# A change to a kernel

A Trainium2 kernel in Tile. Each change is traced through the code before it is run; then its result is given, and at the end why.

## The inputs

From the reference program:

~~~python
D_MODEL = 1024
BATCH = 1
SEQ = 512
DEPTH = 2
GRID_W = 64
CTX_LEN = 256
HEAD_DIM = 64
N_HEADS = D_MODEL // HEAD_DIM
HEADS_A = N_HEADS // 2
HEADS_B = N_HEADS - HEADS_A
GQA_GROUP = 4
KV_A = HEADS_A // GQA_GROUP
KV_B = HEADS_B // GQA_GROUP
WINDOW = 128
Q_BLOCK = 128
HEADS_C = D_MODEL // (2 * HEAD_DIM)
FFN_HIDDEN = ((8 * D_MODEL // 3 + 255) // 256) * 256
ROPE_THETA = 10000.0
EPS = 1e-6
NEG_INF = -1e30
N_EVEN = (DEPTH + 1) // 2
N_ODD = DEPTH // 2
EVEN_IN = (HEADS_A + 2 * KV_A + HEADS_B + 2 * KV_B) * HEAD_DIM
EVEN_OUT = (HEADS_A + HEADS_B) * HEAD_DIM
ODD_IN = 3 * 2 * HEADS_C * HEAD_DIM
ODD_OUT = HEADS_C * 2 * HEAD_DIM
kernel_name = "hybrid_dit_window_axial_diff_prefix"
_drawn_inputs = setup_inputs
def setup_inputs(seed: int = 0) -> dict:
    key = jax.random.key(seed)
    ks = jax.random.split(key, 26)
    f32 = jnp.float32
    def nrm(k, shape, s):
        return jax.random.normal(k, shape, f32) * s
    def gain(k, shape):
        return 1.0 + 0.02 * jax.random.normal(k, shape, f32)
    D, F, d = D_MODEL, FFN_HIDDEN, HEAD_DIM
    return {
        "x": nrm(ks[0], (BATCH, SEQ, D), 1.0),
        "c": nrm(ks[1], (BATCH, D), 1.0),
        "ctx": nrm(ks[2], (BATCH, CTX_LEN, D), 1.0),
        "c_ctx": nrm(ks[3], (D,), 1.0),
        "mod_w": nrm(ks[4], (DEPTH, D, 6 * D), 0.5 * D ** -0.5),
        "mod_b": nrm(ks[5], (DEPTH, 6 * D), 0.02),
        "norm_mix_w": gain(ks[6], (DEPTH, D)),
        "norm_ffn_w": gain(ks[7], (DEPTH, D)),
        "ev_w_in": nrm(ks[8], (N_EVEN, D, EVEN_IN), D ** -0.5),
        "ev_w_out": nrm(ks[9], (N_EVEN, EVEN_OUT, D), EVEN_OUT ** -0.5),
        "ev_qn_a": gain(ks[10], (N_EVEN, d)),
        "ev_kn_a": gain(ks[11], (N_EVEN, d)),
        "ev_qn_b": gain(ks[12], (N_EVEN, d)),
        "ev_kn_b": gain(ks[13], (N_EVEN, d)),
        "ev_sink_a": nrm(ks[14], (N_EVEN, HEADS_A), 0.5),
        "od_w_in": nrm(ks[15], (N_ODD, D, ODD_IN), D ** -0.5),
        "od_w_out": nrm(ks[16], (N_ODD, ODD_OUT, D), ODD_OUT ** -0.5),
        "od_qn": gain(ks[17], (N_ODD, d)),
        "od_kn": gain(ks[18], (N_ODD, d)),
        "od_lq1": nrm(ks[19], (N_ODD, d), 0.1),
        "od_lk1": nrm(ks[20], (N_ODD, d), 0.1),
        "od_lq2": nrm(ks[21], (N_ODD, d), 0.1),
        "od_lk2": nrm(ks[22], (N_ODD, d), 0.1),
        "od_subln": gain(ks[23], (N_ODD, 2 * d)),
        "ffn_w_in": nrm(ks[24], (DEPTH, D, 2 * F), D ** -0.5),
        "ffn_w_out": nrm(ks[25], (DEPTH, F, D), F ** -0.5),
    }
def setup_inputs(seed=0):
    import zlib
    import numpy as np
    out = dict(_drawn_inputs(seed))
    spreads = {}
    factors = {'norm_mix_w': 8.0,
     'norm_ffn_w': 6.625,
     'ev_qn_a': 8.0,
     'ev_kn_a': 8.0,
     'ev_qn_b': 8.0,
     'ev_kn_b': 8.0,
     'ev_sink_a': 8.0,
     'od_qn': 8.0,
     'od_kn': 8.0,
     'od_lq1': 8.0,
     'od_lk1': 8.0,
     'od_lq2': 37.516,
     'od_lk2': 8.0,
     'od_subln': 197.35}
    for name, (base, spread) in spreads.items():
        noise = np.random.default_rng([zlib.crc32(name.encode()), seed]).standard_normal(out[name].shape)
        drawn = base * np.exp(spread * noise) if base else spread * noise
        out[name] = __import__('jax').numpy.asarray(drawn.astype(out[name].dtype))
    for name, factor in factors.items():
        out[name] = (out[name] * factor).astype(out[name].dtype)
    return out
~~~

## The kernel

This version passes the check below. Parts that the changes do not touch are left out, as marked.

~~~python
import math
from contextlib import ExitStack, contextmanager
import numpy as np
import concourse.bass as bass
import concourse.tile as tile
from concourse import mybir
from concourse._compat import with_exitstack
F32 = mybir.dt.float32
F32R = mybir.dt.float32r
BF16 = mybir.dt.bfloat16
AF = mybir.ActivationFunctionType
ALU = mybir.AluOpType
AX = mybir.AxisListType
AP = bass.AP
P = 128
D = 1024
KT = D // P
SEQ = 512
CTX = 256
NT = (SEQ + CTX) // P
NTX = SEQ // P
TOK = SEQ + CTX
HD = 64
FFN = 2816
NF = FFN // P
# ... lines 26 to 29 left out
CTX_FIRST = (4, 5, 0, 1, 2, 3)
# ... lines 31 to 38 left out
    step, n = dims[-1]
# ... lines 40 to 46 left out
def backbone(es: ExitStack, tc: tile.TileContext, x, c, ctx, c_ctx, mod_w, mod_b, norm_mix_w, norm_ffn_w,
# ... lines 48 to 51 left out
    PSUM = bass.MemoryType.PSUM
    cp = es.enter_context(tc.tile_pool(name="cp", bufs=1))
    keep = es.enter_context(tc.tile_pool(name="keep", bufs=1))
    small = es.enter_context(tc.tile_pool(name="small", bufs=6))
    dram = es.enter_context(tc.tile_pool(name="dram", bufs=1, space=bass.MemoryType.DRAM))
    p_1 = es.enter_context(tc.tile_pool(name="p_1", bufs=1, space=PSUM))
    p_sc = None
    turn = {"acc": 0, "tr": 0, "sum": 0}
    def phase_pool(name, side="left", **kw):
        return tc.tile_pool(name=name, bufs=1, side=side, reuse_waits="tile", **kw)
    class Pool:
        def __init__(self, name, side="left", **kw):
            self.cm = phase_pool(name, side, **kw)
            self.pool = self.cm.__enter__()
        def close(self):
            self.cm.__exit__(None, None, None)
    def raw_tile(shape, name):
        return keep.tile(shape, F32, name=name, tag="raw", bufs=2)
    def acc_tile(name, n=512, one=None):
        if one is None:
            one = turn["acc"] = 1 - turn["acc"]
        return p_1.tile([P, 512], F32, name=name, tag=f"acc{one}")[:, :n]
    def z_tile(name, shape):
        return acc_tile(name).rearrange("p (k c) -> p k c", c=P)
    def tr_tile(name, shape, dt=F32, one=None):
        if one is None:
            one = turn["tr"] = 1 - turn["tr"]
        return p_1.tile(shape, dt, name=name, tag=f"tr{one}")
    @contextmanager
    def behind(*names):
        with ExitStack() as st:
            for name in names:
                if name in turn:
                    st.enter_context(tc.issue_after(turn[name].ins))
            yield
    def f32(ap):
        return ap.bitcast(F32)
# ... lines 89 to 91 left out
    rows = start.pool.tile([48, P], F32, name="rows")
# ... lines 93 to 106 left out
    nc.scalar.copy(maskb, mk)
    neghalf = cp.tile([P, 8], F32, name="neghalf")
    nc.gpsimd.memset(neghalf, -0.5)
    nc.scalar.activation(rows[0:16, :], rows[0:16, :], AF.Silu)
    pcol = tr_tile("pcol", [P, 48])
    nc.tensor.transpose(pcol, rows, ident[0:48, 0:48])
    cols = cp.tile([P, 48], F32, name="cols")
    nc.vector.tensor_copy(cols, pcol)
    pb = tr_tile("pb", [P, 96])
    nc.tensor.transpose(pb, brows, ident[0:96, 0:96])
    bcol = cp.tile([P, 2, 6, KT], F32, name="bcol")
    nc.vector.tensor_copy(bcol.rearrange("p l j k -> p (l j k)"), pb)
    s_pad = cp.tile([P, KT, 32], F32, name="s_pad")
    nc.gpsimd.memset(s_pad, 0.0)
    nc.vector.tensor_copy(s_pad[:, :, 0:2], cols[:, 0:16].rearrange("p (i k) -> p k i", i=2))
    sel2 = cst[:, C_S2:C_S2 + 2]
    def rsqrt(ss, n, inv, tag):
        r = small.tile([P, n], F32, name="rs_" + tag, tag="rs_" + tag)
        nc.gpsimd.tensor_scalar(r, ss, inv, EPS, ALU.mult, ALU.add)
        nc.gpsimd.tensor_tensor(r, r, neghalf[:, :n], ALU.pow)
# ... lines 127 to 133 stand in the diff
            wide.pool.tile([P, 1024], F32, name="mod", tag="sc", bufs=2)[:, :width]
        kp = KT // pieces
        for pc in range(pieces):
            w = new_tile([P, kp, width], "modw")
            nc.sync.dma_start(
                w, mod_w[l, pc * kp * P:(pc + 1) * kp * P, c0:c0 + width].rearrange("(j p) n -> p j n", p=P))
            for a in range(kp):
                k = pc * kp + a
                j = k % 4
                nc.tensor.matmul(ps[32 * j:32 * j + 32, :], s_pad[:, k, :], w[:, a, :],
# ... lines 144 to 196 stand in the diff
        if part in (1, 4):
            f = 0 if part == 1 else 1
            w0 = 16 + 16 * f + 8 * l
            nc.vector.scalar_tensor_tensor(aff[l][:, f, k0:k1, 0:streams], mc, 1.0,
                                           bc(cols[:, w0 + k0:w0 + k1], 2, streams), ALU.add, ALU.mult)
    gmem = {}
    def gate_mem(l, part, i, bank=None):
        ps = tr_tile("gps", [KT, P]) if bank is None else p_1.tile([KT, P], F32, name="gps", tag=bank)
        nc.tensor.transpose(ps, modc[l][:, part, :, i], ident)
        row = small.tile([KT, P], F32, name="grow", tag="grow", bufs=2)
        nc.vector.tensor_copy(row, ps)
        mem = gmem[l, part, i] = dram.tile([KT, P], F32, name="gmem", tag=f"gmem{l}{part}{i}")
        nc.sync.dma_start(mem, row)
    def gate_row(l, part, i, pool):
        if (l, part, i) not in gmem:
            gate_mem(l, part, i)
        g = pool.tile([P, D], F32, name=f"g{i}", tag=f"g{i}")
        with tc.issue_after(turn["load"].ins):
            nc.sync.dma_start(g, dram_rows(gmem[l, part, i].rearrange("k p -> (k p)")))
        return g
    hT = [[keep.tile([P, KT, SEQ], F32R, name=f"hT{j}", tag=f"hT{j}"), None] for j in range(2)]
    def ctx_room(shape, dtype, name):
        return [keep.tile(shape, dtype, name=f"{name}{j}", tag=f"hTc{j}") for j in range(2)]
    def open_ctx():
# ... lines 221 to 227 left out
    def norm_steps(t, xt, l, f, pool, tags=(("nh", 2), ("nhc", 2)), room=None, bank=tr_tile, to=None):
# ... lines 229 to 238 left out
        for g in range(2):
# ... lines 240 to 243 left out
            for k in range(4):
                kk = 4 * g + k
# ... lines 246 to 250 left out
            hi, lo = (to(j, g) if to else tile_T(j, t)[:, ks] for j in range(2))
# ... lines 252 to 257 left out
    def unit(pool, views, shape, bufs, name, sub=None, new_tile=raw_tile):
        raw = new_tile(shape, name + "r")
        for dst, src in views(raw):
            turn["load"] = nc.sync.dma_start(dst, src)
        p_hi, p_lo = pool if isinstance(pool, tuple) else (pool, pool)
        hi = p_hi.tile(shape, F32R, name=name + "h", tag="whi", bufs=bufs)
        lo = p_lo.tile(shape, F32R, name=name + "l", tag="wlo", bufs=bufs)
        nc.scalar.copy(hi, raw)
        (sub or nc.vector).tensor_sub(lo, raw, f32(hi))
        return hi, lo
# ... lines 268 to 331 left out
        parts = [p for p in ((0, 0, nq), (1, nq, nk)) if p[2]]
# ... lines 333 to 344 left out
    def project(ps, t, ws, c0, c1, ks=range(KT)):
# ... lines 346 to 352 left out
    def residual(xt, ps, g, n, pool=None, eng=nc.vector, rb=2):
        tmp = ps if pool is None else pool.tile([P, 512], F32, name="rtmp", tag="rtmp", bufs=rb)
# ... lines 355 to 357 left out
        hi = pool.tile(shape, F32R, name=tag + "h", tag=tag + "h", bufs=bufs)
        lo = pool.tile(shape, F32R, name=tag + "l", tag=tag + "l", bufs=bufs)
        turn[tag] = nc.scalar.copy(hi, src), nc.vector.tensor_sub(lo, src, f32(hi))
        return hi, lo
    def weights0(b, wp, sub, new_tile=raw_tile):
# ... lines 363 to 366 left out
            def views(raw, u=u):
                for c0, c1, s in ((0, 256, qc), (256, 320, kc), (320, 384, vc)):
                    yield raw[:, :, c0:c1], ev_w_in[0, u * 256:(u + 1) * 256, s:s + c1 - c0].rearrange(
                        "(j p) n -> p j n", p=P)
# ... lines 371 to 432 left out
        P4 = mp.tile([P, 4, TOK], F32, name="Pt", tag="Pt", bufs=2)
# ... lines 434 to 505 left out
            def views(raw, u=u):
                for j in range(3):
                    yield raw[:, :, j * P:(j + 1) * P], od_w_in[
                        0, u * 256:(u + 1) * 256, j * D + h * P:j * D + (h + 1) * P].rearrange(
                        "(j p) n -> p j n", p=P)
# ... lines 511 to 515 left out
        banks = {}
# ... lines 517 to 605 left out
        nc.scalar.activation(oc, av, AF.Copy, scale=rc[:, 0:1])
# ... lines 607 to 611 left out
    def out_units(wp, w_out, subs=(nc.gpsimd,), rooms=(raw_tile,)):
        ws = []
        for k in range(KT):
            def views(raw, k=k):
                yield raw, w_out[0, k * P:(k + 1) * P, :]
            ws.append(unit(wp, views, [P, D], 8, "wo", subs[k % len(subs)], rooms[k % len(rooms)]))
        return ws
    class OutProj:
# ... lines 620 to 623 left out
        def operand(self, t):
# ... lines 625 to 627 left out
            if self.l == 0:
                nc.scalar.copy(ohi, self.o_t[t])
                nc.gpsimd.tensor_sub(olo, self.o_t[t], f32(ohi))
                return
            for q in range(2):
                pt = tr_tile("opt", [P, 4, P])
                for k in range(4):
                    kk = 4 * q + k
                    nc.tensor.transpose(pt[:, k, :], self.o_t[t][:, kk * P:(kk + 1) * P], ident)
                nc.scalar.copy(ohi[:, 4 * q:4 * q + 4], pt)
                nc.vector.tensor_sub(olo[:, 4 * q:4 * q + 4], pt, f32(ohi[:, 4 * q:4 * q + 4]))
        def sums(self, t, bank=None, pool=None, add=nc.vector):
            ohi, olo = tile_T(0, t), tile_T(1, t)
            for n in range(2):
                ps = acc_tile("ops", one=bank)
                for k in range(KT):
                    a, b = (z[:, n * 512:(n + 1) * 512] for z in self.ws[k])
                    nc.tensor.matmul(ps, ohi[:, k, :], a, start=k == 0, stop=False)
                    nc.tensor.matmul(ps, ohi[:, k, :], b, start=False, stop=False)
                    nc.tensor.matmul(ps, olo[:, k, :], a, start=False, stop=k == KT - 1)
                residual(self.xs[t], ps, self.g[0 if t < NTX else 1], n, pool, add, 1)
# ... lines 649 to 661 stand in the diff
            i = QUARTERS.index(name) % 2
            if not i:
                wide.append(raw_tile([P, 2, 4, P], "wr"))
            return wide[-1][:, i]
        return first_raw
    def gate_up_blocks(l, N, H, order, first_raw, next_raw, ring, ahead, early, tmp, deep, hid, singles, z, after, done=None):
        raw, sums, ops, psum, tmps = {}, {}, {}, {}, {}
        def uses(f, p):
            return p[:2] if p in plain else PRODUCTS[p][0]
        plain = [w + th for w in QUARTERS for th in "12"]
        steps = [s for s in order if not callable(s)]
        last = {(f, uses(f, p)): i for i, (f, p) in enumerate(steps)}
        need = list(dict.fromkeys((f, uses(f, p)) for f, p in steps))
        loaded = 0
        def load(f):
            nonlocal loaded
            while loaded <= min(f, NF - 1):
                for name in QUARTERS:
                    c0 = loaded * P + (FFN if name[0] == "U" else 0)
                    u = int(name[1]) - 1
                    w = raw[loaded, name] = (first_raw if loaded == 0 else next_raw)(name)
                    turn["load"] = nc.sync.dma_start(
                        w, ffn_w_in[l, u * 512:(u + 1) * 512, c0:c0 + P].rearrange("(j p) n -> p j n", p=P))
                loaded += 1
        def source(n):
            if n >= len(need):
                return
            f, name = need[n]
            load(f)
# ... lines 691 to 695 left out
            else:
                w = tr_tile("ws", [P, 4, P])
                a, b, op = {"S1": ((f, "U1"), (f, "U2"), ALU.add), "S2": ((f, "S1"), (f, "G1"), ALU.subtract),
                            "S4": ((f, "G2"), (f, "S2"), ALU.subtract)}[name]
                nc.vector.tensor_tensor(w, raw[a], raw[b], op)
            raw[f, name] = w
        def operand(n):
            source(n + 1)
            if n < len(need):
                w = raw[need[n]]
                hi, lo = early[n] if n < len(early) else (
                    ring.tile([P, 4, P], F32R, name=name, tag=name, bufs=ahead) for name in ("wbh", "wbl"))
                nc.scalar.copy(hi, w)
                ops[need[n]] = hi, lo
            if n:
                f, name = need[n - 1]
                hi, lo = ops[need[n - 1]]
                (nc.gpsimd if name == "G2" else nc.vector).tensor_sub(lo, raw[need[n - 1]], f32(hi))
                if name == "U2":
                    load(f + 2)
        def bank(f, i):
            if (f, i) not in psum:
                b = i if isinstance(i, int) else i[0]
                psum[f, i] = z("pz") if b == 2 else singles.pool.tile([P, 512], F32, name=f"p{b}", tag=f"p{b}", bufs=2)
            return psum[f, i]
        def product(f, p):
            whi, wlo = ops[f, uses(f, p)]
            if p in plain:
                b, th = f"B{p[1:]}", int(p[2]) - 1
                ps = bank(f, (int(p[0] == "U"), th))[:, :N]
                first, final = p[1] == "1", p[1] == "2"
            else:
                _, b, i = PRODUCTS[p]
                ps = bank(f, i)[:, :N]
                first, final = p in ("P1", "P2", "P5"), p in ("P2", "P3", "P4")
            for k in range(4):
                for q, (w, h) in enumerate(((whi, 0), (whi, 1), (wlo, 0))):
                    nc.tensor.matmul(ps, w[:, k, :], H[b][h][:, k, :], start=first and k == 0 and q == 0,
# ... lines 734 to 740 stand in the diff
                if (f, "cg") not in tmps:
                    tmps[f, "cg"] = tmp.tile([P, 2 * N], F32, name="cg", tag="cg", bufs=deep)
                return tmps[f, "cg"]
            if p == "P1":
                copied("s1")
            elif p == "P5":
                copied("s5")
            elif p == "P6":
                copied("s2")
            elif p in ("P2", "P3"):
                a, s = (0, "s1") if p == "P2" else (1, "s2")
                nc.vector.tensor_add(gates()[:, a * N:(a + 1) * N], ps, tmps[f, s])
                if p == "P3":
                    nc.scalar.activation(gates(), gates(), AF.Silu)
            elif p == "P7":
                tmps[f, "c2"] = bank(f, 0)[:, N:2 * N] if N <= 256 else small_tile()
                nc.vector.tensor_add(tmps[f, "c2"], ps, tmps[f, "s5"])
            elif p == "P4":
# ... lines 759 to 773 stand in the diff
            with behind(*((after,) if n >= len(early) else ())):
                operand(n)
            n += 1
        for s in order:
            if callable(s):
                s()
                continue
            product(*s)
            for _ in range(2 if i > 2 else 0):
                if n <= len(need) and (n < len(early) + ahead or last[need[n - ahead]] <= i):
                    operand(n)
                    n += 1
            i += 1
    def split_into(to, src):
# ... lines 788 to 821 stand in the diff
                nc.tensor.matmul(ps, hh, b, start=False, stop=False)
# ... lines 823 to 835 stand in the diff
                done(t, n)
    def way_out1(xs, hidr, pool, places_w, places_h):
        banks = [p_1.tile([P, 512], F32, name="dps", tag=tag) for tag in ("tr0", "tr1", "acc0", "acc1")]
        banks += [singles.pool.tile([P, 512], F32, name="dps", tag=tag, bufs=2) for tag in ("p0", "p0", "p1", "p1")]
        places = [(t, n) for t in range(NTX) for n in range(2)]
        held = 4
        ready = {}
        def ready_hid(f):
            def views(raw):
                yield raw, ffn_w_out[1, f * P:(f + 1) * P, :]
            if f < len(places_w):
                raw = raw_tile([P, D], "wdr")
                turn["load"] = nc.sync.dma_start(raw, ffn_w_out[1, f * P:(f + 1) * P, :])
                w, h = places_w[f], places_h[f]
                split_into(w, raw.rearrange("p (k c) -> p k c", k=4))
                split_into(h, hidr[f].rearrange("p (k c) -> p k c", k=2))
            else:
                w = [z.rearrange("p (k c) -> p k c", k=4) for z in unit(pool, views, [P, D], 5, "wd")]
                h = [pool.tile([P, 2, SEQ // 2], F32R, name=name, tag=name, bufs=5) for name in ("hdh", "hdl")]
                split_into(h, hidr[f].rearrange("p (k c) -> p k c", k=2))
            ready[f] = h, w
        def sums(f, i):
            (t, n), ps = places[i], banks[i]
            hh, hl = (z[:, t // 2, t % 2 * P:(t % 2 + 1) * P] for z in ready[f][0])
            a, b = (z[:, 2 * n:2 * n + 2, :] for z in ready[f][1])
            nc.tensor.matmul(ps, hh, a, start=f == 0, stop=False)
            nc.tensor.matmul(ps, hh, b, start=False, stop=False)
            nc.tensor.matmul(ps, hl, a, start=False, stop=f == NF - 1)
# ... lines 864 to 875 left out
    class Pairs:
# ... lines 877 to 884 left out
        def step(self):
# ... lines 886 to 907 left out
        return start.pool.tile(shape, F32, name=name, tag="mw", bufs=6)
    def start_mod(n):
        for part in range(2):
            mod_chunk(0, part, n, raw_tile if n == 3 and part == 0 else start_tile, start.pool, f"acc{part}", p_sc)
    p_sc = Pool("p_sc0", space=PSUM)
    wp = Pool("mw0", "right")
    xs = {t: load_x(t) for t in CTX_FIRST[:2]}
# ... lines 915 to 921 left out
        nc.scalar.activation(h, xs[t], AF.Square, accum_out=ss)
# ... lines 923 to 953 left out
    for _ in proj:
# ... lines 955 to 957 left out
    for b in range(4):
        order = CTX_FIRST if b < 3 else tuple(range(NT))
# ... lines 960 to 967 left out
        if b == 3:
# ... lines 969 to 971 left out
            wp = Pool("w0", "right")
            opa = Pool("opa", "right")
            xs = [None] * NT
# ... lines 975 to 977 left out
        for t in order:
            for hp in range(2):
# ... lines 980 to 985 left out
                if b == 3 and hp == 0 and t == 3:
                    room = [z[:, 0] for z in ctx_room([P, 1, KT, P], F32, "nroom")]
# ... lines 988 to 998 left out
                if proj:
                    with tc.high_priority(60):
                        next(proj)
            for _ in range(MODS0[b] if t % 2 or not proj else 0):
                if mods:
                    mod_chunk(*mods.pop(0), raw_tile, at.pool, "acc0")
        if b == 1:
            for i in range(2):
                gate_mem(0, 2, i)
# ... lines 1008 to 1011 left out
    for t in (4, 5):
        oproj.sums(t)
    odd.close()
    at.close()
    half = TOK // 2
    nh_tiles = half // P
    blk = Pool("blk0")
    rawh = Pool("rawh0")
# ... lines 1020 to 1026 stand in the diff
        h = wide[:, :D].rearrange("p (k c) -> p k c", c=P)
        c0 = (t - nh_tiles) * P
        norms[t] = norm_steps(t, xs[t], 0, 1, None, room=(h, [z[:, :, c0:c0 + P] for z in rh]),
                              bank=tr_tile if t < NT - 1 else z_tile, to=lambda j, g, c0=c0: b2[g][j][:, :, c0:c0 + P])
        with tc.high_priority(300):
            if t < NT - 1:
                for _ in norms[t]:
                    pass
            else:
                next(norms[t])
    opa.close()
    wp.close()
    p_sc.close()
    singles = Pool("singles0", space=PSUM)
    blkt = Pool("blkt0", "right")
# ... lines 1042 to 1058 stand in the diff
            split_into(H["T1"], t1)
            nc.vector.tensor_sub(b22, b22, t1)
            split_into(H["T2"], b22)
            split_into(H["T3"], b12)
    def last_difference():
        h21, l21 = (f32(z) for z in H["B21"])
        b22 = rh[1]
        with tc.high_priority(300):
            nc.vector.tensor_sub(b22, h21, b22)
            nc.vector.tensor_add(b22, b22, l21)
            split_into(H["T4"], b22)
        rawh.close()
# ... lines 1071 to 1119 stand in the diff
            def call():
                with tc.high_priority(300):
                    for _ in late_norms[t]:
                        pass
            return call
        def done0(t, n):
            if n == 0:
                return
            if t < NTX:
                nc.sync.dma_start(out[0, t * P:(t + 1) * P, :], xs[t])
            late_norms[t] = norm_steps(t, xs[t], 1, 0, out0.pool, (("nh", 2), ("nhc", 1)))
# ... lines 1131 to 1142 stand in the diff
                pass
# ... lines 1144 to 1154 stand in the diff
    subln = at.pool.tile([P, P], F32, name="subln")
    nc.sync.dma_start(subln, dram_rows(od_subln[0]))
    nc.vector.tensor_scalar(subln, subln, 1.0 - LAM_INIT, None, ALU.mult)
    nlam = neg_lambda(at.pool)
    states = [Pool(f"state{i}") for i in range(3)]
    state = [None] * 8
    late = []
    def stream():
        for h in range(8):
            proj = in_proj1(h, tabs, wp.pool, states[(7 - h) % 3].pool, wh, at.pool, late)
            state[h] = next(proj)
            yield from proj
    tiles = stream()
    emitted = 0
    def emit(n):
        nonlocal emitted
        while emitted < min(n, 8 * NT):
            next(tiles)
            emitted += 1
    emit(NT)
    o_t = [keep.tile([P, D], F32, name=f"o{t}", tag="xo", bufs=6) for t in range(NTX)]
    xs = [None] * NTX
    for h in range(8):
# ... lines 1178 to 1186 stand in the diff
                wp = Pool("w1", "right")
                opa = Pool("opa", "right")
                ws = out_units(wp.pool, od_w_out, (nc.gpsimd, nc.vector), (raw_tile, raw_tile, lambda shape, name:
                               opa.pool.tile(shape, F32, name=name, tag="wor", bufs=1)))
                oproj = OutProj(1, ws, o_t, xs, opa.pool)
            if h == 7 and 0 < t <= 3:
                oproj.operand(t - 1)
                with tc.high_priority(-1000):
                    oproj.sums(t - 1, 0, opa.pool, nc.gpsimd)
            emit((h + 1) * NT + 2 + (2, 3, 5, 6)[t])
    att.flush()
    for t in range(3, NTX):
        oproj.operand(t)
        oproj.sums(t)
    states[0].close()
    at.close()
    low = Pool("hid_low")
    hidr = {}
    def slot(name, pool, shape=(P, 4, SEQ), dtype=F32):
        return pool.pool.tile(list(shape), dtype, name=name, tag="hid", bufs=3)
    nc.scalar.activation(small.tile([P, 1], F32, name="nss", tag="nss"), neghalf[:, 0:1], AF.Silu)
    rh = [slot(f"rawh{kh}", low) for kh in range(2)]
    first = [slot("first0", low, (P, 4, 4, P), F32R)]
    nh = ctx_room([P, 2, KT, P], F32, "nroom")
    norms = []
    for t in range(NTX):
        norms.append(norm_steps(t, xs[t], 1, 1, None, room=(nh[t // 2][:, t % 2], [z[:, :, t * P:(t + 1) * P] for z in rh]),
                                bank=tr_tile if t < 3 else z_tile))
# ... lines 1215 to 1221 left out
    singles = Pool("singles1", space=PSUM)
    high = Pool("hid_high")
    first.append(slot("first1", high, (P, 4, 4, P), F32R))
    ring = Pool("ring1")
    hop = Pool("hop1")
    tmp = Pool("tmp1")
    half = SEQ // 2
# ... lines 1229 to 1235 left out
    H = {f"B{kh + 1}{th + 1}": [cut(z, kh, th) for z in whole] for kh in range(2) for th in range(2)}
    H |= {"T1": t1, "T2": [z[:, 0:4, :] for z in tc2], "T3": [z[:, 4:8, :] for z in tc2], "T4": H["B12"]}
    b11, b12, b21, b22 = (z[:, :, half * th:half * (th + 1)] for z in rh for th in range(2))
    def differences():
# ... lines 1240 to 1247 left out
    def last_difference():
# ... lines 1249 to 1254 left out
    early = [(z[:, 2 * j], z[:, 2 * j + 1]) for z in first for j in range(2)]
    first_raw = raw_quarters()
    def next_raw(name):
        return ring.pool.tile([P, 4, P], F32, name="wr", tag="wr", bufs=8)
# ... lines 1259 to 1307 left out
    arrays, args = {}, []
# ... lines 1309 to 1312 left out
    for i, (shape, dtype) in enumerate(_OUTS):
# ... lines 1314 to 1320 left out
~~~

## The check

Each version is built for the chip and then run in the instruction-level simulator with its race detector on. The run must end, and the outputs must be finite and agree with the reference within bounds. A version can fail by a data race, a semaphore race, a deadlock, NaN or inf, wrong values, a read of memory that it has not written, or a refusal by the build. The simulator fills memory that was never written with NaN and refuses most reads of bytes that still belong to an earlier tile. Tile gives a tile its slot at its first write; tiles of one tag take their slots in the order in which the code first writes them, while other ready work may be reordered; a deadlock over slots is found when the kernel is built.

## Change 1, to the kernel above

~~~diff
--- before.py
+++ after.py
@@ -127,7 +127,7 @@
         return r
     modc = [cp.tile([P, 6, KT, 2], F32, name=f"modc{l}") for l in range(2)]
     aff = [cp.tile([P, 2, KT, 2], F32, name=f"aff{l}") for l in range(2)]
-    def mod_chunk(l, part, n, new_tile, pool, bank, wide=None, room=("modr", 1)):
+    def mod_steps(l, part, n, new_tile, pool, bank, wide=None, room=("modr", 1)):
         width, pieces = 256, 2
         c0 = part * D + n * width
         ps = p_1.tile([P, width], F32, name="mod", tag=bank) if wide is None else \
@@ -144,53 +144,84 @@
                                  start=k < 4, stop=k >= 4, tile_position=(0, 32 * j))
         r = pool.tile([P, width], F32, name="modr", tag=room[0], bufs=room[1])
         nc.scalar.copy(r, ps)
+        yield
         nb = width // P
         k0, k1 = n * nb, (n + 1) * nb
         pc2 = p_1.tile([P, nb, 2], F32, name="modcol", tag=bank)
         for b in range(nb):
             nc.tensor.matmul(pc2[:, b, :], r[:, b * P:(b + 1) * P], sel2, start=True, stop=True)
         add_mod(l, part, k0, k1, pc2, 2)
-    def mods_by_pool(chunks, pool, bank=None):
+    def mod_chunk(*args, **kw):
+        for _ in mod_steps(*args, **kw):
+            pass
+    def mod_stream(groups, pool, bank):
         width = 256
+        pieces = [(g, c, pc) for g in groups for c in g for pc in range(2)]
+        accs, raws, full, rows = {}, [], [], []
         def bank_tile(name, shape):
-            return tr_tile(name, shape) if bank is None else p_1.tile(shape, F32, name=name, tag=bank)
-        all_accs = []
-        for l, part, n, streams in chunks:
-            c0 = part * D + n * width
-            accs = [pool.tile([P, width], F32, name="ma", tag="ma", bufs=4) for _ in range(streams)]
-            for pc in range(2):
-                w = pool.tile([P, 4, width], F32, name="modw", tag="mw", bufs=2)
-                nc.sync.dma_start(
-                    w, mod_w[l, pc * 4 * P:(pc + 1) * 4 * P, c0:c0 + width].rearrange("(j p) n -> p j n", p=P))
-                for i, acc in reversed(list(enumerate(accs))):
-                    pr = pool.tile([P, 4, width], F32, name="modp", tag="mp", bufs=1) if i else w
+            one = bank()
+            return tr_tile(name, shape) if one is None else p_1.tile(shape, F32, name=name, tag=one)
+        def load(g, c, pc):
+            l, part, n, streams = c
+            w = pool.tile([P, 4, width], F32, name="modw", tag="mw", bufs=3)
+            nc.sync.dma_start(w, mod_w[l, pc * 4 * P:(pc + 1) * 4 * P, part * D + n * width:
+                                       part * D + (n + 1) * width].rearrange("(j p) n -> p j n", p=P))
+            raws.append((g, c, pc, w))
+        def products(g, c, pc, w):
+            streams = c[3]
+            if not pc:
+                accs[c] = [pool.tile([P, width], F32, name="ma", tag="ma", bufs=6) for _ in range(streams)]
+            for i, acc in enumerate(accs[c]):
+                scale = [cols[:, 8 * i + 4 * pc + k:8 * i + 4 * pc + k + 1] for k in range(4)]
+                if i == 0 and (streams == 2 or c[2] % 2 == 0):
                     for k in range(4):
-                        kk = 8 * i + 4 * pc + k
-                        nc.scalar.activation(pr[:, k], w[:, k], AF.Copy, scale=cols[:, kk:kk + 1])
-                    nc.gpsimd.tensor_add(pr[:, 0:2], pr[:, 0:2], pr[:, 2:4])
-                    if pc == 0:
-                        nc.gpsimd.tensor_add(acc, pr[:, 0], pr[:, 1])
-                    else:
-                        nc.gpsimd.tensor_add(pr[:, 0], pr[:, 0], pr[:, 1])
-                        nc.gpsimd.tensor_add(acc, acc, pr[:, 0])
-            all_accs.extend(accs)
-        def finish():
+                        if pc or k:
+                            nc.vector.scalar_tensor_tensor(acc, w[:, k], scale[k], acc, ALU.mult, ALU.add)
+                        else:
+                            nc.vector.tensor_scalar(acc, w[:, k], scale[k], None, ALU.mult)
+                    continue
+                pr = pool.tile([P, 4, width], F32, name="modp", tag="mp", bufs=1)
+                for k in range(4):
+                    nc.scalar.activation(pr[:, k], w[:, k], AF.Copy, scale=scale[k])
+                nc.gpsimd.tensor_add(pr[:, 0:2], pr[:, 0:2], pr[:, 2:4])
+                if pc:
+                    nc.gpsimd.tensor_add(pr[:, 0], pr[:, 0], pr[:, 1])
+                    nc.gpsimd.tensor_add(acc, acc, pr[:, 0])
+                else:
+                    nc.gpsimd.tensor_add(acc, pr[:, 0], pr[:, 1])
+            if pc and c == g[-1]:
+                full.append(g)
+        def sums(g):
+            every = [acc for c in g for acc in accs.pop(c)]
+            m = len(every)
             ps = bank_tile("modrow", [P, width])
-            for j, acc in enumerate(all_accs):
+            for j, acc in enumerate(every):
                 nc.tensor.matmul(ps[32 * j:32 * j + 32, :], cst[:, C_ONE:C_ONE + 32], acc, start=True, stop=True,
                                  tile_position=(0, 32 * j))
-            m = len(all_accs)
-            r = all_accs[0]
+            r = every[-1]
             nc.scalar.copy(r[:32 * m], ps[:32 * m])
+            yield
             ps = bank_tile("modcol", [P, 2, m])
             for b in range(2):
                 nc.tensor.matmul(ps[:, b, :], r[:32 * m, b * P:(b + 1) * P], cst[:32 * m, C_S4:C_S4 + m],
                                  start=True, stop=True)
             i = 0
-            for l, part, n, streams in chunks:
+            for l, part, n, streams in g:
                 add_mod(l, part, 2 * n, 2 * n + 2, ps[:, :, i:i + streams], streams)
                 i += streams
-        return finish
+        while pieces or raws or full or rows:
+            if rows:
+                for _ in rows.pop():
+                    pass
+            if full:
+                rows.append(sums(full.pop()))
+                next(rows[0])
+            if len(raws) == 2 or not pieces and raws:
+                with behind("evac"):
+                    products(*raws.pop(0))
+            if pieces:
+                load(*pieces.pop(0))
+            yield
     def add_mod(l, part, k0, k1, ps, streams):
         mc = modc[l][:, part, k0:k1, 0:streams]
         nc.vector.tensor_tensor(mc, ps, bc(bcol[:, l, part, k0:k1], 2, streams), ALU.add)
@@ -649,13 +680,23 @@
     PRODUCTS = {"P1": ("G1", "B11", 0), "P2": ("G2", "B21", 2), "P3": ("S4", "B22", 1), "P4": ("U2", "T4", 0),
                 "P5": ("S1", "T1", 1), "P6": ("S2", "T2", 0), "P7": ("S3", "T3", 0)}
     QUARTERS = ("G1", "U1", "G2", "U2")
-    def block_order(first_half, second_half, hooks=None):
+    def block_order(first_half, second_half):
         order = [(0, w + "1") for w in QUARTERS] + [first_half, (1, "P1"), (1, "P2")]
         order += [(0, w + "2") for w in QUARTERS] + [second_half] + [(1, p) for p in ("P5", "P6", "P3", "P7")]
-        for f in range(2, NF):
-            order += [(f, "P1"), (f, "P5"), (f - 1, "P4")] + [(f, p) for p in ("P6", "P2", "P7", "P3")]
-            order += (hooks or {}).get(f, [])
+        return order + block_rest(2)
+    def block_rest(f0, hook=None, done=(1,)):
+        order = []
+        step = [hook] if hook else []
+        for f in range(f0, NF):
+            order += [(f, "P1"), (f, "P5")] + [(f - 1, "P4")] * (f - 1 in done or f > f0) + step
+            order += [(f, p) for p in (("P6", "P2", "P3", "P7") if f < NF - 1 else ("P6", "P2", "P7", "P3"))] + step
         return order + [(NF - 1, "P4")]
+    def block_order0(last_norm, differences, last_difference, hook):
+        order = []
+        for th, after in (("1", (last_norm, differences)), ("2", (None, last_difference))):
+            for f in range(2):
+                order += [(f, w + th) for w in QUARTERS] + [after[f]] * bool(after[f])
+        return order + block_rest(2, hook, ())
     def raw_quarters():
         wide = []
         def first_raw(name):
@@ -734,7 +775,7 @@
                                      stop=final and k == 3 and q == 2, skip_group_check=True)
             def copied(tag):
                 c = tmps[f, tag] = tmp.tile([P, N], F32, name=tag, tag=tag, bufs=deep)
-                nc.scalar.copy(c, ps)
+                turn["evac"] = nc.scalar.copy(c, ps)
             def small_tile():
                 return tmp.tile([P, N], F32, name="c2", tag="c2", bufs=1)
             def gates():
@@ -759,15 +800,16 @@
                 if N <= 256:
                     nc.vector.tensor_mul(hid(f), gates(), bank(f, 0)[:, :2 * N])
                 else:
-                    nc.vector.tensor_mul(hid(f)[:, :N], gates()[:, :N], ps)
-                    nc.vector.tensor_mul(hid(f)[:, N:], gates()[:, N:], tmps[f, "c2"])
+                    for a, c in enumerate((ps, tmps[f, "c2"])):
+                        nc.vector.tensor_mul(hid(f, a), gates()[:, a * N:(a + 1) * N], c)
+                        done(f, a)
             elif p[:2] == "G2":
                 tmps[f, "sg"] = small_tile()
                 nc.scalar.activation(tmps[f, "sg"], ps, AF.Silu)
             elif p[:2] == "U2":
-                nc.vector.tensor_mul(hid(f)[:, th * N:(th + 1) * N], tmps[f, "sg"], ps)
-            if done and p in ("P4", "U22"):
-                done(f)
+                nc.vector.tensor_mul(hid(f, th) if done else hid(f)[:, th * N:(th + 1) * N], tmps[f, "sg"], ps)
+                if done:
+                    done(f, th)
         source(0)
         n = i = 0
         while n < len(QUARTERS) + 2:
@@ -788,34 +830,33 @@
         hi, lo = to
         nc.scalar.copy(hi, src)
         nc.vector.tensor_sub(lo, src, f32(hi))
-    def way_out0(xs, hidm, pool, places_w, places_h, hooks, done):
+    def way_out0(xs, hidm, pool, places, raws, hook, hooks, done):
         held = 2
         g = [gate_row(0, 5, i, pool) for i in range(2)]
         for p, tiles in enumerate(((4, 5, 0), (1, 2, 3))):
-            banks = [singles.pool.tile([P, 512], F32, name="dps", tag=tag, bufs=2) for tag in ("p0", "p0", "p1", "p1")]
-            banks += [p_1.tile([P, 512], F32, name="dps", tag=tag) for tag in (("tr0", "tr1"), ("acc0", "acc1"))[p]]
-            places = [(t, n) for t in tiles for n in range(2)]
+            banks = [p_1.tile([P, 512], F32, name="dps", tag=tag) for tag in (("tr0", "tr1"), ("acc0", "acc1"))[p]]
+            banks += [singles.pool.tile([P, 512], F32, name="dps", tag=tag, bufs=2) for tag in ("p1", "p1", "p0", "p0")]
+            sums_of = [(t, n) for t in tiles for n in range(2)]
             ready = {}
-            raws = raw_tile([P, len(places_w), 3, P], "hr") if not p else None
             def ready_hid(f):
-                def views(raw):
-                    yield raw, ffn_w_out[0, f * P:(f + 1) * P, :]
-                early = not p and f < len(places_w)
-                raw = raws[:, f] if early else pool.tile([P, 3, P], F32, name="hr", tag="hr", bufs=3)
+                if not p and f < len(raws):
+                    raw = raws[f]
+                else:
+                    raw = pool.tile([P, 3, P], F32, name="hr", tag="hr", bufs=3)
                 for a, b, t in ((0, 2, 4), (2, 3, 0)) if not p else ((0, 3, 1),):
                     nc.sync.dma_start(raw[:, a:b], hidm[f][:, t * P:(t + b - a) * P].rearrange("p (t c) -> p t c", c=P))
-                if early:
-                    wr = raw_tile([P, D], "wdr")
-                    turn["load"] = nc.sync.dma_start(wr, ffn_w_out[0, f * P:(f + 1) * P, :])
-                    w, h = places_w[f], places_h[f]
-                    split_into(w, wr.rearrange("p (k c) -> p k c", k=4))
+                wr = raw_tile([P, D], "wdr")
+                turn["load"] = nc.sync.dma_start(wr, ffn_w_out[0, f * P:(f + 1) * P, :])
+                if p:
+                    w = [pool.tile([P, 4, 256], F32R, name=name, tag=name, bufs=3) for name in ("wdh", "wdl")]
+                    h = [pool.tile([P, 3, P], F32R, name=name, tag=name, bufs=3) for name in ("hdh", "hdl")]
                 else:
-                    w = [z.rearrange("p (k c) -> p k c", k=4) for z in unit(pool, views, [P, D], 3, "wd")]
-                    h = [pool.tile([P, 3, P], F32R, name=name, tag=name, bufs=3) for name in ("hdh", "hdl")]
+                    w, h = places[f % len(places)]
+                split_into(w, wr.rearrange("p (k c) -> p k c", k=4))
                 split_into(h, raw)
                 ready[f] = h, w
             def sums(f, i):
-                (t, n), ps = places[i], banks[i]
+                (t, n), ps = sums_of[i], banks[i]
                 hh, hl = (z[:, tiles.index(t)] for z in ready[f][0])
                 a, b = (z[:, 2 * n:2 * n + 2, :] for z in ready[f][1])
                 nc.tensor.matmul(ps, hh, a, start=f == 0, stop=False)
@@ -823,13 +864,14 @@
                 nc.tensor.matmul(ps, hl, a, start=False, stop=f == NF - 1)
             for f in range(NF - held):
                 ready_hid(f)
-                for i in range(len(places)):
+                for i in range(len(sums_of)):
                     sums(f, i)
+                hook(p, f)
                 for call in hooks.get((p, f), ()):
                     call()
             for f in range(NF - held, NF):
                 ready_hid(f)
-            for i, (t, n) in enumerate(places):
+            for i, (t, n) in enumerate(sums_of):
                 for f in range(NF - held, NF):
                     sums(f, i)
                 residual(xs[t], banks[i], g[0 if t < NTX else 1], n)
@@ -1020,7 +1062,6 @@
     b2 = [[blk.pool.tile([P, 4, half], F32R, name=f"b{kh + 1}2{j}") for j in range(2)] for kh in range(2)]
     rh = [rawh.pool.tile([P, 4, half], F32, name=f"rawh{kh}") for kh in range(2)]
     wide = rawh.pool.tile([P, 4 * half], F32, name="nhs")
-    first = rawh.pool.tile([P, 2, 4, P], F32R, name="first")
     nc.scalar.activation(small.tile([P, 1], F32, name="nss", tag="nss"), neghalf[:, 0:1], AF.Silu)
     norms = {}
     for t in range(nh_tiles, NT):
@@ -1042,17 +1083,19 @@
     ring = Pool("ring0", "right")
     tmp = Pool("tmp0", "right")
     t13 = [[blkt.pool.tile([P, 4, half], F32R, name=f"t{i}{j}") for j in range(2)] for i in (1, 3)]
-    t2 = [z.rearrange("p k c -> p (k c)")[:, :4 * half].rearrange("p (k c) -> p k c", c=half)
-          for z in ctx_room([P, KT, TOK - SEQ], F32R, "hTt")]
+    rows4 = [z.rearrange("p k c -> p (k c)") for z in ctx_room([P, KT, TOK - SEQ], F32R, "hTt")]
+    t2 = [z[:, :4 * half].rearrange("p (k c) -> p k c", c=half) for z in rows4]
     H = {f"B{kh + 1}1": [hT[j][0][:, 4 * kh:4 * kh + 4, 0:half] for j in range(2)] for kh in range(2)}
     H |= {"B12": b2[0], "B22": b2[1], "T1": t13[0], "T2": t2, "T3": t13[1], "T4": b2[0]}
     mods0 = []
+    def last_norm():
+        with tc.high_priority(300):
+            for _ in norms[NT - 1]:
+                pass
     def differences():
         t1 = wide.rearrange("p (k c) -> p k c", c=half)
         (h11, l11), (b12, b22) = (f32(z) for z in H["B11"]), rh
         with tc.high_priority(300):
-            for _ in norms[NT - 1]:
-                pass
             nc.vector.tensor_sub(t1, b12, h11)
             nc.gpsimd.tensor_sub(b12, b22, b12)
             nc.vector.tensor_sub(t1, t1, l11)
@@ -1071,49 +1114,41 @@
         mods0.append(Pool("mods0"))
     hidm = [dram.tile([P, TOK], F32, name=f"hidm{f}", tag=f"hidm{f}") for f in range(NF)]
     stage = {}
-    def hid_stage(f):
-        if f not in stage:
-            stage[f] = tmp.pool.tile([P, TOK], F32, name="hid", tag="hid", bufs=1)
-        return stage[f]
-    def hid_store(f):
-        nc.sync.dma_start(hidm[f], stage.pop(f))
+    def hid_stage(f, th):
+        stage[f, th] = tmp.pool.tile([P, half], F32, name="hid", tag="hid", bufs=2)
+        return stage[f, th]
+    def hid_store(f, th):
+        nc.sync.dma_start(hidm[f][:, th * half:(th + 1) * half], stage.pop((f, th)))
     def one_z(name):
         return acc_tile(name, one=0)
-    def mod_by_pe(n):
-        def call():
-            pool = mods0[0].pool
-            mod_chunk(0, 5, n, lambda shape, name: pool.tile(shape, F32, name=name, tag="mw", bufs=2), pool, "acc1",
-                      room=("ma", 4))
-            if n == 3:
-                for i in range(2):
-                    gate_mem(0, 5, i, "acc1")
-        return call
-    waiting = []
-    def mod_start(chunks, pool, bank):
-        return lambda: waiting.append(mods_by_pool(chunks, pool().pool, bank))
-    def mod_end(*parts):
-        def call():
-            waiting.pop(0)()
-            for part in parts:
-                gate_mem(1, part, 0, "acc1")
-        return call
+    parts = [(0, 5), (1, 0), (1, 1)]
+    groups = [[(l, part, n + a, 2) for a in range(2)] for l, part in parts for n in (0, 2)]
+    groups.append([(1, 2, n, 1) for n in range(4)])
+    streams = {}
+    def mod_hook():
+        if not streams:
+            streams[0] = mod_stream(groups, mods0[0].pool, lambda: "acc1")
+        if next(streams[0], True):
+            gate_hook(0)
+    gates = {0: [(0, 5, 0), (0, 5, 1), (1, 2, 0)], 1: [(1, 5, 0)]}
+    def gate_hook(p, bank="acc1"):
+        if gates[p]:
+            gate_mem(*gates[p].pop(0), bank)
     def next_raw0(name):
         return ring.pool.tile([P, 4, P], F32, name="wr", tag="wr", bufs=6)
-    rest = [(1, part, n, 2 if part < 2 else 1) for part in range(6) for n in range(4)]
-    groups = [rest[2 * i:2 * i + 2] for i in range(4)] + [rest[8 + 4 * i:12 + 4 * i] for i in range(4)]
-    hooks = {f: [mod_by_pe(f - 2)] for f in range(2, 6)}
-    for i, f in enumerate((6, 9, 12, 15, 18)):
-        hooks.setdefault(f, []).append(mod_start(groups[i], lambda: mods0[0], "acc1"))
-        hooks.setdefault(f + 2, []).append(mod_end(*((2,) if i == 4 else ())))
     with tc.manual_schedule(engines={mybir.EngineType.PE}):
-        gate_up_blocks(0, half, H, block_order(differences, last_difference, hooks), raw_quarters(), next_raw0, ring.pool, 6,
-                       [(first[:, 0], first[:, 1])], tmp.pool, 1, hid_stage, singles, one_z, "scaled4", hid_store)
+        early = [[z[0][:, 4 * a:4 * a + 4, half:] for z in hT] for a in range(2)]
+        gate_up_blocks(0, half, H, block_order0(last_norm, differences, last_difference, mod_hook), raw_quarters(),
+                       next_raw0, ring.pool, 6, early, tmp.pool, 1, hid_stage, singles, one_z, "scaled4", hid_store)
         tmp.close()
         ring.close()
         blkt.close()
         mods0[0].close()
         blk.close()
         out0 = Pool("out0")
+        wlo = Pool("wlo", "right")
+        whi = Pool("whi", "right")
+        wt = Pool("wt", "right")
         mods1 = Pool("mods1", "right")
         late_norms = {}
         def finish_norm(t):
@@ -1131,12 +1166,18 @@
             if t in (4, 5, 0):
                 with tc.high_priority(300):
                     next(late_norms[t])
-        hooks = {(0, 1): [mod_start(groups[5], lambda: mods1, "acc1")], (0, 6): [mod_end()],
-                 (0, 7): [mod_start(groups[6], lambda: mods1, "acc1")], (0, 12): [mod_end()],
-                 (0, 13): [mod_start(groups[7], lambda: mods1, "acc1")], (0, 19): [mod_end(5), mods1.close, open_ctx],
-                 (1, 2): [finish_norm(4)], (1, 3): [finish_norm(5)], (1, 4): [finish_norm(0)]}
-        way_out0(xs, hidm, out0.pool, [[z[:, :, 0:256] for z in H[b]] for b in ("B11", "B21")],
-                 [[z[:, j].rearrange("p (t c) -> p t c", c=P) for z in t2] for j in range(2)], hooks, done0)
+        rows = [[z[0][:, 2 * a:2 * a + 2, :].rearrange("p a (b c) -> p (a b) c", c=256) for z in hT] for a in range(4)]
+        places = [(rows[a], [z[:, a].rearrange("p (t c) -> p t c", c=P) for z in t2]) for a in range(4)]
+        raws = [f32(z)[:, 4 * half:5 * half].rearrange("p (t c) -> p t c", c=P) for z in rows4]
+        turn["pass"] = 0
+        streams[1] = mod_stream([[(1, part, n, 1) for n in range(4)] for part in (3, 4, 5)], mods1.pool,
+                                lambda: ("acc1", None)[turn["pass"]])
+        def mod_hook1(p, f):
+            turn["pass"] = p
+            if f % 10 not in (2, 5, 9) and next(streams[1], True):
+                gate_hook(1, None)
+        hooks = {(1, 0): [open_ctx], (1, 3): [finish_norm(4)], (1, 5): [finish_norm(5)], (1, 7): [finish_norm(0)]}
+        way_out0(xs, hidm, out0.pool, places, raws, mod_hook1, hooks, done0)
     with tc.high_priority(300):
         for t in (1, 2, 3):
             for _ in late_norms[t]:
@@ -1144,11 +1185,9 @@
     singles.close()
     p_sc = Pool("p_sc1", space=PSUM)
     fp = out0
-    wlo = Pool("wlo", "right")
+    mods1.close()
     wp = Pool("mw1", "right")
-    whi = Pool("whi", "right")
     wh = (whi.pool, wlo.pool)
-    wt = Pool("wt", "right")
     tabs = head_tables(wt.pool, od_qn[0], od_kn[0], 2, 2)
     fp.close()
     at = Pool("mix1")
@@ -1178,9 +1217,9 @@
         for t in range(NTX):
             att.push(attend1(h, t, state[h], o_t, nlam, subln, at.pool))
             if h == 7 and t == 0:
+                wp.close()
                 wt.close()
                 whi.close()
-                wp.close()
                 wlo.close()
                 states[2].close()
                 states[1].close()
~~~

### Trace

**1. The diff, hunk by hunk.**
- `mod_chunk` becomes the generator `mod_steps` plus a draining wrapper. `mods_by_pool` becomes `mod_stream`, with tags "ma" (6), "mw" (3) and "mp" (1), banks from `bank()`, and vector products for stream 0.
- `block_order` is split. `block_rest` now orders P3 before P7 except at the last f. The new `block_order0` runs f=0 and f=1 with plain quarter products, th outer and f inner.
- `copied` records `turn["evac"]`.
- The N>256 branch of P4 and the U2 branch use `hid(f, a)` and `done(f, a)`.
- `way_out0` takes its banks as tr/acc, p1, p1, p0, p0. Its places are rotated by `f % len(places)`, and it has a hook.
- Block 0 setup: `first` is gone from `rawh`; `rows4` and `last_norm` are added; `differences` loses the norm.
- `hid_stage` and `hid_store` work by half ([P,384], bufs=2), with `mod_hook` and `gate_hook`. `early` is now two pairs of hT columns `half:`. `wlo`, `whi` and `wt` are opened earlier.
- `mods1.close` and `wp.close` move.

**2. `mod_stream`: do the slots last?** Trip 1 loads piece 0, trip 2 loads piece 1, and trip 3 runs `products` on piece 0 and loads piece 2. Group 0 is two chunks of two streams, so it holds four "ma" tiles. Its piece 3 is consumed on trip 6, which sets `full`. Trip 7 starts `sums`, then allocates two more "ma" tiles, making six. Trip 8 finishes the rows. Trip 9 asks for two tiles whose last readers are the row matmuls of trip 7. "mw" holds at most the one being consumed, one waiting and one loading, which is three. This holds for four single-stream chunks too, as they allocate one tile every second piece.

**3. Are the products right?** For i=0, `scale[k]` is `cols[:, 4*pc+k]` and `w[:, k]` is row block 4*pc+k. The first product (`pc`=0, k=0) writes `acc` by `tensor_scalar`, and the others add to it. For i=1 the products go through `pr` and GpSimd, all in SBUF. `r = every[-1]` is overwritten after the matmul that reads it as an operand, and Tile tracks that. m is 4 in every group, so `r[:128]` is fully written before the selector matmul.

**4. `behind("evac")`.** The first hook call comes after (2, P5), whose `copied("s5")` has set the entry. The P5 and P6 evacuations do not depend on the modulation products queued behind them, so the added scalar-queue edge closes no cycle.

**5. Strassen order in `block_rest`.** Bank 0 gathers P1, P6, P7 and P4; bank 1 gathers P5 and P3. P3 reads s2, which was saved at P6. P7 reads s5, which was saved at P5. Swapping P3 and P7 changes neither sum. For f=2 in block 0, `(f - 1 in done or f > f0)` is false, so no P4 of f=1 is emitted, which matches f=1 being plain. How S3 is made lies in lines left out.

**6. Activation halves in block 0.** H["T4"] is `b2[0]`, which is also B12. `last_difference` stands after the th "2" quarters of f=1, and no later product names B12. `last_norm` precedes the first use of B12 at (0, G12). The order of the activations is sound.

**7. The `early` destinations.** `z[0][:, 4*a:4*a+4, half:]` is [P,4,128], columns 384 to 511 of hT. B11 and B21 read 0:384 only, so there is no overlap. The old readers of tile 3's columns come earlier in the code and are tracked.

**8. Is each weight operand complete before its product?** `operand(n)` does `nc.scalar.copy(hi, w)` for need[n], but the low part only for need[n-1]: `hi, lo = ops[need[n - 1]]` followed by `tensor_sub(lo, ...)`. So the low half of need[k] is written by `operand(k + 1)`.

With `block_order0`, steps 0–3 are (0, G11 U11 G21 U21), 4–7 are (1, G11 U11 G21 U21), 8–11 are f=0 with th "2", and 12–15 are f=1 with th "2". `need` is therefore: 0 (0,G1), 1 (0,U1), 2 (0,G2), 3 (0,U2), 4 (1,G1), 5 (1,U1), 6 (1,G2), 7 (1,U2), 8 (2,G1).

Run the loop with `ahead`=6 and `len(early)`=2:
- Preamble, `while n < len(QUARTERS) + 2`: operands 0..5, so highs 0..5 and lows 0..4; n=6.
- i=0,1,2: products only, since `range(2 if i > 2 else 0)` is empty.
- i=3: product (0,U21), then n=6 and n=7 pass `n < len(early) + ahead` (8). Highs 6 and 7 and lows 5 and 6 are written; n=8.
- i=4: product (1,G11) uses need[4], complete. For n=8, `8 < 8` is false. The other arm asks `last[need[2]] <= 4`; need[2] is (0,G2), last used at G22, step 10. Nothing is emitted.
- i=5: need[5] is complete; 10 <= 5 is false.
- i=6: need[6] is complete; 10 <= 6 is false.
- i=7: product (1,U21) takes `whi, wlo = ops[1, "U2"]`. The high is written, but the low belongs to `operand(8)`, which has not been called.

The product loop `((whi, 0), (whi, 1), (wlo, 0))` emits four matmuls that take `wlo[:, k, :]` as an operand. `operand(8)` can be emitted only after step 10.

**9. Could something else write that tile first?** `lo` for n=7 comes from `ring.tile(... tag "wbl", bufs=ahead)`. The only writer of `ops[...][1]` is the `tensor_sub` in `operand`. The callables `last_norm` and `differences` do not touch it, and they do not advance `i` or `n`. Tile orders accesses by the code's order, so the later subtraction is a write after this read, never its producer.

**10. Was the same gap in the old order?** The old order had one early pair, giving a limit of 7. Its need began (0: G1,U1,G2,U2), (1,G1), (1,G2), (1,S1). Step 5 needed need[5], whose low came with operand(6), allowed by `6 < 7`; need[6] was first used at step 10, by which time n=7 had been released by need[1]'s last use at step 7. The new order uses eight operands before any is released, one more than lows can be made for.

**11. Remaining places.** `hid_stage` has two half tiles per store, and `done` follows each `tensor_mul`. In `way_out0`, four rotating places of [P,4,256] and [P,3,128] cover `held`=2. The pools on the right now close in the order mods1, then later wp, wt, whi, wlo, which is stack order. No earlier fault appears there.

**12. Weighing.** The finding of step 8 is fixed by the code's own counters and holds on every schedule: the (1,U21) product reads a low-part tile with no earlier write. It is met early in block 0's FFN. The simulator would see unwritten or foreign bytes, or the builder would stop because the tile has no slot at its read. The forecast is a read of unwritten memory, with a build-time slot deadlock or refusal as the less likely form.

Verdict before the run: it reads memory that it has not written, or goes out of bounds (chance of passing: 6 in 100).

### Result

The version read memory that it had not written, or went out of bounds.

~~~text
RuntimeError: Attempt to read data for sbuf tensor wbl_4999 (id: 715) accessed memory that's potentially conflicting with
  - woh_3867 (line 294, id: 605)
~~~

## Trying a fix

Step 8 of the trace found this fault: `wbl_4999` is the low part of (1, U2), read by product (1, U21) with no earlier write, where `woh_3867` lay before. The repair must write that low part without needing a ring slot for the next high part, so neither pool grows and the new order stays.

~~~diff
--- before.py
+++ after.py
@@ -741,4 +741,11 @@
                 nc.vector.tensor_tensor(w, raw[a], raw[b], op)
             raw[f, name] = w
+        lows = set()
+        def low(n):
+            key = need[n]
+            if key not in lows:
+                lows.add(key)
+                hi, lo = ops[key]
+                (nc.gpsimd if key[1] == "G2" else nc.vector).tensor_sub(lo, raw[key], f32(hi))
         def operand(n):
             source(n + 1)
@@ -751,6 +758,5 @@
             if n:
                 f, name = need[n - 1]
-                hi, lo = ops[need[n - 1]]
-                (nc.gpsimd if name == "G2" else nc.vector).tensor_sub(lo, raw[need[n - 1]], f32(hi))
+                low(n - 1)
                 if name == "U2":
                     load(f + 2)
@@ -821,4 +827,5 @@
                 s()
                 continue
+            low(need.index((s[0], uses(*s))))
             product(*s)
             for _ in range(2 if i > 2 else 0):
~~~

Before product (1, U21) the high and raw parts of need[7] exist, so `low` can write the missing part; `operand(8)` then skips it and still calls `load(3)`. Its high part waits for step 10, whose matmuls come earlier on TensorE. Later counts give every product both parts, and tile sizes and slot counts stay. What remains is a second fault hidden behind this one, in the half stages, the modulation streams or the earlier-opened pools. Chance of passing: 66 in 100.

The patched version passed the check.

The run confirms that both parts of every weight are now written before use, and that the parts the read fault hid also pass; the patched version was not run on a chip. The patch cures the fault: `low` writes the missing subtraction before product (1, U21), adds no order beyond that read, and gives up nothing of the change. That `wbl_4999` is the tile of (1, U2) fits the pass but is not printed.

## Why change 1 failed

The rule that decides is the check's: for most reads, the bytes of a tile must be written before they are read. Before the change, `need[6]`, first used at step 10, got its low part from `operand(7)` at step 7, so the one-call lag in `operand` did no harm. A chip would be harmed too, by the code: product (1, U21) would take leftover bytes as its low weights (not run).

The trace in hindsight. The forecast was right. Step 8 decided it: its counts (limit 8, `need[2]` last used at step 10, read at step 7) recount correctly, and step 10 explains the old order rightly.

Step 11 is false in "two half tiles per store": each `hid_store(f, th)` pops and stores one [P, 384] tile, and two is the tag's `bufs=2`. Step 3 is incomplete: single-stream chunks with odd n also go through `pr`.

The first result settles step 12's doubt: the program was built, and a read check stopped it, not a slot deadlock or refusal. Step 5 left S3's making to unprinted lines. In the patched version's pass the check found no second fault behind the first.

To carry over. When a change reorders the consumers of a ring whose second half is written one call late, run the emission counter against the release condition and check that both halves of each operand are emitted before its first use.
